# A change to a kernel

A Trainium2 kernel in raw Bass for eight cores. Each change is traced through the code before it is run; then its result is given, and at the end why.

## The inputs

From the reference program:

~~~python
D_MODEL = 1024
BATCH = 16
SEQ = 2048
DEPTH = 2
DEC_BATCH = 8
DEC_SEQ = 32
PAST_LEN = 2048
CHUNK = 64
W_ATTN = D_MODEL // 4
W_CONV = D_MODEL // 4
W_GMLP = D_MODEL // 4
W_POOL = D_MODEL // 4
MIX_WIDTH = W_ATTN + W_CONV + W_GMLP + W_POOL
HEAD_DIM = 64
N_Q_HEADS = W_ATTN // HEAD_DIM
N_KV_HEADS = 2
Q_PER_KV = N_Q_HEADS // N_KV_HEADS
KV_WIDTH = N_KV_HEADS * HEAD_DIM
WINDOW = 128
WINDOW_CHUNKS = WINDOW // CHUNK
ROPE_THETA = 500000.0
ROT_DIM = HEAD_DIM // 4
CONV_WIDTH = 3
GMLP_CHUNK = 128
GMLP_GROUPS = 4
GMLP_GROUP_DIM = W_GMLP // GMLP_GROUPS
POOL_WINDOWS = (2, 4, 8, 16)
POOL_GROUP_DIM = W_POOL // len(POOL_WINDOWS)
POOL_HIST = max(POOL_WINDOWS) - 1
D_FF = 2816
FFN_CONV_WIDTH = 3
NORM_EPS = 1e-6
PROJ_WIDTH = W_ATTN + 2 * KV_WIDTH + 3 * W_CONV + 2 * W_GMLP + W_POOL
kernel_name = 'hybrid_streaming_encoder_step'
def setup_inputs(seed: int = 0) -> dict:
    key = jax.random.key(seed)
    ks = jax.random.split(key, 24)
    f32 = jnp.float32
    def nrm(k, shape, s):
        return jax.random.normal(k, shape, f32) * s
    return {
        'x_prompt': nrm(ks[0], (BATCH, SEQ, D_MODEL), 1.0),
        'x_sample': nrm(ks[1], (DEC_BATCH, DEC_SEQ, D_MODEL), 1.0),
        'cache_attn_k': nrm(ks[2], (DEC_BATCH, DEPTH, WINDOW, N_KV_HEADS, HEAD_DIM), 1.0),
        'cache_attn_v': nrm(ks[3], (DEC_BATCH, DEPTH, WINDOW, N_KV_HEADS, HEAD_DIM), 1.0),
        'state_conv': nrm(ks[4], (DEC_BATCH, DEPTH, CONV_WIDTH - 1, W_CONV), 1.0),
        'state_pool': nrm(ks[5], (DEC_BATCH, DEPTH, POOL_HIST, W_POOL), 1.0),
        'state_ffn_conv': nrm(ks[6], (DEC_BATCH, DEPTH, FFN_CONV_WIDTH - 1, 2 * D_FF), 1.0),
        'g_mix': 1.0 + nrm(ks[7], (DEPTH, D_MODEL), 0.01),
        'w_in': nrm(ks[8], (DEPTH, D_MODEL, PROJ_WIDTH), D_MODEL ** -0.5),
        'attn_sink': nrm(ks[9], (DEPTH, N_Q_HEADS), 0.5),
        'conv_w': nrm(ks[10], (DEPTH, CONV_WIDTH, W_CONV), CONV_WIDTH ** -0.5),
        'gmlp_ln_g': 1.0 + nrm(ks[11], (DEPTH, W_GMLP), 0.01),
        'gmlp_ln_b': nrm(ks[12], (DEPTH, W_GMLP), 0.01),
        'gmlp_w': nrm(ks[13], (DEPTH, GMLP_GROUPS, GMLP_CHUNK, GMLP_CHUNK), GMLP_CHUNK ** -0.5),
        'gmlp_b': nrm(ks[14], (DEPTH, GMLP_GROUPS, GMLP_CHUNK), 0.01),
        'pool_w': nrm(ks[15], (DEPTH, len(POOL_WINDOWS), POOL_GROUP_DIM, POOL_GROUP_DIM), POOL_GROUP_DIM ** -0.5),
        'pool_scale': 1.0 + nrm(ks[16], (DEPTH, W_POOL), 0.01),
        'w_out': nrm(ks[17], (DEPTH, MIX_WIDTH, D_MODEL), MIX_WIDTH ** -0.5),
        'g_ffn': 1.0 + nrm(ks[18], (DEPTH, D_MODEL), 0.01),
        'w_up': nrm(ks[19], (DEPTH, D_MODEL, 2 * D_FF), D_MODEL ** -0.5),
        'ffn_conv_w': nrm(ks[20], (DEPTH, FFN_CONV_WIDTH, 2 * D_FF), FFN_CONV_WIDTH ** -0.5),
        'w_down': nrm(ks[21], (DEPTH, D_FF, D_MODEL), D_FF ** -0.5),
        'g_final': 1.0 + nrm(ks[22], (D_MODEL,), 0.01),
    }
~~~

## The kernel

This version passes the check below. Parts that the changes do not touch are left out, as marked.

~~~python
import numpy as np
from contextlib import ExitStack
import concourse.bass as bass
import concourse.mybir as mybir
from concourse.bass_utils import run_bass_kernel_spmd
F32 = mybir.dt.float32
BF16 = mybir.dt.bfloat16
AF = mybir.ActivationFunctionType
AX = mybir.AxisListType
ALU = mybir.AluOpType
NCORES = 8
D = 1024
# ... lines 13 to 22 left out
NUT = NJ
NDT = 16
NFT = NUT + NDT
NST = 16
# ... lines 27 to 38 left out
def _rope_tables(pos):
# ... lines 40 to 45 left out
    ct = np.ones((128, T), np.float32)
# ... lines 47 to 125 left out
    def inc(self, *key):
        self.n += self.step
        assert key not in self.val, key
        self.val[key] = self.n
        return self.sem, self.step
    def at(self, *key):
        return self.sem, 1 if self.known is None else self.known[key]
class Ring:
    def __init__(self, bufs):
        self.bufs, self.keys, self.place = bufs, [], {}
    def add(self, *key):
        self.place[key] = len(self.keys)
        self.keys.append(key)
    def buf(self, *key):
        return self.bufs[self.place[key] % len(self.bufs)]
    def slot(self, *key):
        return self.place[key] % len(self.bufs)
    def before(self, *key):
        n = self.place[key] - len(self.bufs)
        return self.keys[n] if n >= 0 else None
class Part:
    def __init__(self, i, x, m):
        u, l = CHAIN[i]
        self.i, self.x, self.u, self.l, self.sm, self.id = i, x, u, l, x == 1, (i, x)
# ... lines 150 to 159 left out
        self.xT = m["xT"][3 if sm else u % 3]
# ... lines 161 to 177 left out
        return [1] if self.first and qb == 0 else [0, 1]
    def col(self, base, i=0):
        return self.l * C_LAYER + base + i
def final_x(i):
# ... lines 182 to 194 stand in the diff
        parts = self.c.parts
        self.setup()
        for s in range(NST + 2):
            mp = parts[s] if s < NST else []
            fp = parts[s - 1] if 1 <= s <= NST else []
            op = parts[s - 2] if s >= 2 and CHAIN[s - 2][1] == 1 else []
            self.start(s, mp, fp)
            if s == 0:
                self.opening(mp)
                continue
# ... lines 205 to 212 stand in the diff
        for q in [q[0] for q in self.c.parts if q[0].u == p.u + 3 and q[0].l == 0]:
            self.x_load(q, c)
    def start(self, s, mp, fp):
        if mp:
            self.tables(mp[0])
    def opening(self, mp):
        main, samp = mp
        for k in range(4):
            self.norm_sq(main, "M", k)
            self.norm_sum(main, "M", k)
        self.norm_rs(main, "M")
# ... lines 224 to 226 left out
        for k in range(8):
            self.norm_hn(main, "M", k)
        self.proj_q(main, 0)
        self.proj_q(main, 1)
        self.proj_k(main)
        for k in range(4):
            self.norm_sq(samp, "M", k)
            self.norm_sum(samp, "M", k)
        self.norm_rs(samp, "M")
        self.conv(main, 0)
        for k in range(8):
            self.norm_hn(samp, "M", k)
        self.scores(main, 0)
        self.exps(main, 0)
        self.proj_q(samp, 0)
        self.proj_q(samp, 1)
        self.proj_k(samp)
# ... lines 244 to 252 left out
        self.proj_u(main, 0)
        self.proj_u(main, 1)
        self.gelu_u(main)
        for tb in range(4):
            self.value(main, tb)
        self.pool_in(main, 0)
        self.pool_in(main, 1)
        self.scores(main, 2)
        self.attend(main, 0)
        self.value_rs(main)
# ... lines 263 to 265 left out
        self.value_ln(main, 0)
        self.value_ln(main, 1)
# ... lines 268 to 273 left out
        self.value_ln(main, 2)
        self.value_ln(main, 3)
        self.pool_mean(main, 0)
# ... lines 277 to 280 left out
        self.pool_out(main, 0)
        self.pool_mean(main, 1)
        self.proj_u(samp, 0)
        self.proj_u(samp, 1)
        self.gelu_u(samp)
        self.attend(main, 3)
        self.back(main, 2)
        self.pool_out(main, 1)
        self.gate(main, 0)
        self.gate(main, 1)
        self.back(main, 3)
        self.gate(main, 2)
        self.gate(main, 3)
# ... lines 294 to 297 left out
        self.pool_in(samp, 0)
        self.pool_in(samp, 1)
# ... lines 300 to 302 left out
        self.value(samp, 0)
# ... lines 304 to 308 left out
        self.pool_mean(samp, 0)
        self.pool_mean(samp, 1)
        self.out(main, 3)
        self.norm_sq(main, "F", 1)
        self.norm_sum(main, "F", 0)
        self.value_rs(samp)
        self.value_ln(samp, 0)
        self.attend(samp, 0)
        self.pool_out(samp, 0)
        self.pool_out(samp, 1)
# ... lines 319 to 322 left out
        self.norm_sum(main, "F", 1)
        self.gate(samp, 0)
# ... lines 325 to 327 left out
        self.norm_sum(main, "F", 2)
        for c in range(4):
            self.out(samp, c)
        self.norm_sum(main, "F", 3)
# ... lines 332 to 337 left out
        for k in range(4):
            self.norm_sq(samp, "F", k)
            self.norm_sum(samp, "F", k)
# ... lines 341 to 346 left out
    def conv(self, p, hf):
        self.conv_h(p, hf)
        self.conv_c(p, hf)
        self.conv_b(p, hf)
    def f_next(self, s, t):
        n = (s - 1) * NFT + t
        for k in (n + 7, n + 3):
            if (k < WIDE) == (k == n + 7):
                self.f_load(1 + k // NFT, k % NFT)
    def slot_up(self, s, j, mp, fp, op):
# ... lines 357 to 362 stand in the diff
            self.f_next(s, j)
            self.up(fp[0], j)
            if s > 1 or j >= 4:
                self.f_store(s, j)
        if j == 1:
# ... lines 368 to 370 left out
        if op and 2 <= j < 10:
            self.fin_y(op[0], j - 2)
        if op and 3 <= j < 11:
            self.fin_store(op[0], j - 3)
        if len(op) > 1 and j == 3:
# ... lines 376 to 381 stand in the diff
        if s == 2 and j == 5:
            self.state_mix(mp[1])
# ... lines 384 to 389 stand in the diff
                self.norm_sq(p, "M", j - 4)
        if j == 9:
            self.norm_rs(main, "M")
        if 10 <= j < 14:
            self.norm_hn(main, "M", 2 * (j - 10))
            self.norm_hn(main, "M", 2 * (j - 10) + 1)
        if j == 13 and both:
            self.norm_rs(mp[1], "M")
            for k in range(8):
                self.norm_hn(mp[1], "M", k)
        for p in mp:
            if j == 14:
                self.proj_q(p, 0)
        for p in mp:
            if j == 14:
                self.proj_q(p, 1)
            if j == 15:
                self.proj_k(p)
        if both:
            if j in (17, 19):
                for p in mp:
                    self.conv_h(p, (j - 17) // 2)
                    self.conv_c(p, (j - 17) // 2)
                    self.conv_b(p, (j - 17) // 2)
        else:
            if j in (16, 18):
                self.conv_h(main, (j - 16) // 2)
                self.conv_c(main, (j - 16) // 2)
            if j in (17, 19):
                self.conv_b(main, (j - 17) // 2)
# ... lines 420 to 422 left out
        for p in mp:
            if j in (20, 21):
                self.proj_u(p, j - 20)
# ... lines 426 to 437 left out
    def slot_down(self, s, d, mp, fp):
        if mp and d == 14:
            self.norm_sum(mp[0], "F", 3)
            for k in range(4 * len(mp) - 4):
                self.norm_sum(mp[1], "F", k)
# ... lines 443 to 463 left out
                self.down(p, d)
                if p.last and d == 4:
                    self.state_save("f", p)
            self.f_store(s, NUT + d)
# ... lines 468 to 473 stand in the diff
        if s == 3 and d == 4:
            for k in range(8):
                self.x_load(self.c.parts[4][0], k)
        if d == 0:
            if both:
                self.state_save("k", mp[1])
            for p in mp:
                self.gelu_u(p)
            for tb in range(4):
                self.value(main, tb)
        if d == 2:
            self.value_rs(main)
# ... lines 486 to 490 left out
        if d == 1:
            self.pool_in(main, 0)
# ... lines 493 to 496 left out
        if d == 2:
            self.pool_in(main, 1)
# ... lines 499 to 502 left out
        if d == 2:
            self.value_ln(main, 0)
            self.value_ln(main, 1)
        if d == 3:
            self.value_ln(main, 2)
            self.value_ln(main, 3)
        if d == 4:
            self.pool_mean(main, 0)
        if d == 5:
            self.gate(main, 0)
            self.gate(main, 1)
            if both:
                self.pool_in(mp[1], 0)
                self.scores(mp[1], 0)
                self.exps(mp[1], 0)
        if d == 6:
            self.pool_out(main, 0)
            self.gate(main, 2)
            self.gate(main, 3)
            self.pool_mean(main, 1)
            if both:
                self.value(mp[1], 0)
# ... lines 525 to 527 left out
                self.pool_in(mp[1], 1)
        if d == 7:
            self.history(main)
            self.pool_out(main, 1)
            self.out(main, 0)
            if both:
                self.turn(mp[1], 0)
                self.pool_mean(mp[1], 0)
                self.m_load(s, 10)
                self.value_rs(mp[1])
                self.value_ln(mp[1], 0)
        if d == 8:
            if both:
                self.attend(mp[1], 0)
                self.pool_mean(mp[1], 1)
                self.pool_out(mp[1], 0)
            self.m_store(s, 8)
        if d == 9:
            if both:
                self.gate(mp[1], 0)
                self.pool_out(mp[1], 1)
# ... lines 549 to 566 left out
        if 11 <= d < 14:
            self.norm_sum(main, "F", d - 11)
# ... lines 569 to 576 left out
        if 0 <= d - 10 - len(mp) + 1 < 3 and s + 1 < NST:
            self.m_load(s + 1, d - 10 - len(mp) + 1)
        if d == 13 and both:
            for k in range(4):
                self.norm_sq(mp[1], "F", k)
    def norm_hn_all(self, p, kind):
        for k in range(8):
            self.norm_hn(p, kind, k)
# ... lines 585 to 590 stand in the diff
    def value(self, p, tb):
        if p.last and tb == p.nb - 1:
            self.c.ring["stg"].add("v", *p.id)
    def scores(self, p, qb):
        self.c.ring["Pn"].add(*p.id, qb)
        self.c.ring["ast"].add(*p.id, qb)
    def turn(self, p, qb):
        for hh in range(2):
            self.c.ring["PT"].add(*p.id, qb, hh)
    def attend(self, p, qb):
        self.c.ring["On"].add(*p.id, qb)
    def fin_sq(self, p, c):
        if c == 7:
            self.c.ring["sq"].add("Y", *p.id, 0)
class TensorE(Engine):
    BANKS = {"nf": [7], "sx": [7], "s": [4, 5, 6]}
    def __init__(self, e, c):
        super().__init__(e, c)
        self.freed = [()] * 8
        self.count = {"up": 0, "dn": 0, "nf": 0, "m": 0, "sx": 0, "s": 0}
        self.mixer = [4, 5, 6, 7]
    def bank(self, kind, key, *freed_by):
        ring = self.mixer if kind == "m" else self.pairs if kind == "up" else self.pairs[0:2] if kind == "dn" else self.BANKS[kind]
# ... lines 614 to 630 left out
    def norm_sum(self, p, kind, k):
        e, s = self.e, self.s
        if k == 0:
            self.bank("s" if kind == "F" and p.i == 0 and p.sm else "nf" if kind == "F" and not p.sm or p.id == (0, 1) else "m", ("norm", kind) + p.id, s.dve_norm.at(kind, *p.id, 7))
        b = self.m["ps"][self.c.bank[("norm", kind) + p.id]]
# ... lines 636 to 642 stand in the diff
        wt = self.c.m_tile(p.i, block // 2)
        b = self.bank("m", (name,) + p.id, freed)
        if not split:
            e.wait_ge(*self.s.dve_norm.at("M", *p.id, 7))
        for k in range(8):
            if split:
                e.wait_ge(*self.s.dve_norm.at("M", *p.id, k))
# ... lines 650 to 652 left out
    def proj_q(self, p, X):
        self.proj(p, "Q%d" % X, X, self.s.dve_mix.at("Q%d" % X, "shuf", *p.id), split=X == 0)
    def proj_k(self, p):
        self.proj(p, "K", 2, self.s.dve_mix.at("K", "shuf", *p.id))
    def conv_h(self, p, hf):
        self.proj(p, "H%d" % hf, 3 + 3 * hf, self.s.act_mix.at("H", hf, *p.id))
    def conv_c(self, p, hf):
        self.proj(p, "C%d" % hf, 4 + 3 * hf, self.s.dve_mix.at("C", hf, *p.id))
    def conv_b(self, p, hf):
        self.proj(p, "B%d" % hf, 5 + 3 * hf, self.s.dve_mix.at("B", hf, *p.id))
    def proj_u(self, p, hf):
        self.proj(p, "U%d" % hf, 9 + hf, self.s.act_mix.at("U", hf, *p.id))
    def value(self, p, tb):
# ... lines 666 to 673 left out
        for k in (0, 2, 1, 3, 4, 5, 6, 7):
            h = p.hnM[:, k, tb * 128:tb * 128 + nt]
            if k == 2:
                e.matmul(b[0:nt, 0:256], lhsT=h, rhs=wa[:, 1792:2048], start=False, stop=False)
                e.matmul(b[0:nt, 256:384], lhsT=h, rhs=wb[:, 0:128], start=False, stop=False)
                continue
# ... lines 680 to 682 left out
    def gate(self, p, tb):
# ... lines 684 to 698 left out
    def pool_in(self, p, hf):
        self.proj(p, "P%d" % hf, 14 + hf, self.s.act_mix.at("P", hf, *p.id))
    def pool_out(self, p, hf):
# ... lines 702 to 725 left out
    def turn(self, p, qb):
        e, s, nq = self.e, self.s, 2 * p.qw
        pn = self.c.ring["Pn"].buf(*p.id, qb)
# ... lines 729 to 739 left out
    def attend(self, p, qb):
# ... lines 741 to 748 left out
        for hh in range(2):
            e.wait_ge(*s.act_mix.at("T", *p.id, qb, hh))
            pt = self.c.ring["PT"].buf(*p.id, qb, hh)
# ... lines 752 to 756 left out
    def back(self, p, qb):
# ... lines 758 to 760 left out
        on = self.c.ring["On"].buf(*p.id, qb)
# ... lines 762 to 765 left out
    def out(self, p, c):
# ... lines 767 to 771 left out
        b = self.bank("m", ("wo",) + p.id + (c,), s.dve_x.at("wo", *p.id, c))
# ... lines 773 to 810 left out
    def down(self, p, d):
        if p.x:
            self.down_part(p, d, 0, HK // 2)
        self.down_part(p, d, HK // 2, HK).then_inc(*self.s.pe_ffn.inc("dn", *p.id, d))
    def down_part(self, p, d, k0, k1):
# ... lines 816 to 819 left out
        if half == 0 and k0 == 0:
            self.bank("dn", ("dn",) + p.id + (c,), s.dve_x.at("dn", *p.id, c))
        b = self.m["ps"][self.c.bank[("dn",) + p.id + (c,)]]
# ... lines 823 to 827 left out
    def fin_sum(self, p):
        e, s = self.e, self.s
        b = self.bank("m", ("norm", "Y") + p.id, s.dve_fin.at("y", *p.id, 7))
        e.wait_ge(*s.pool_fin.at("acc", *p.id, 7))
        e.matmul(b[:, 0:p.n], lhsT=self.m["ones"][:, :], rhs=self.c.ring["sq"].buf("Y", *p.id, 0)[:, 0:p.n], start=True, stop=True).then_inc(*s.pe_norm.inc("Y", *p.id, 0))
class ScalarE(Engine):
    def act(self, out, in_, func, **kw):
        return self.e.activation(out=out, in_=in_, func=func, **kw)
# ... lines 836 to 840 left out
    def norm_sq(self, p, kind, k):
        e, s, n = self.e, self.s, p.n
        hn = p.hnM if kind == "M" else p.hnF
        hv = hn[:].bitcast(F32)
        if k == 0 and p.prev:
            if kind == "M":
                e.wait_ge(*s.pe_mix.at("P1", *p.prev))
            else:
                e.wait_ge(*s.pe_ffn.at("up", *p.prev, NJ - 1, 1))
        if k >= 2:
            e.wait_ge(*s.pool_norm.at(kind, *p.id, k - 2))
        if k == 0 and kind == "M" and self.c.fin_in(p):
            e.wait_ge(*s.pool_fin.at("acc", *self.c.fin_in(p), 7))
        for z in range(2):
            i, c = 2 * (k % 2) + z, 2 * k + z
            if kind == "F":
                e.wait_ge(*s.dve_x.at("wo", *p.id, c))
            elif p.l == 1:
                e.wait_ge(*s.dve_x.at("dn", p.i - 2, p.x, c))
            else:
# ... lines 861 to 872 stand in the diff
    def proj_k(self, p):
        if p.last:
            e, s = self.e, self.s
            e.wait_ge(*s.dve_mix.at("K", "sum", *p.id))
            if p.same:
# ... lines 878 to 884 left out
    def conv_h(self, p, hf):
        e, s = self.e, self.s
        e.wait_ge(*s.pe_mix.at("H%d" % hf, *p.id))
        before = self.c.conv_before(p, hf)
        if before:
            e.wait_ge(*s.dve_mix.at("C", before[0], *before[1]))
        self.act(self.m["SC"][3][:, 0:p.n], self.ps("H%d" % hf, *p.id)[:, 0:p.n], AF.Copy).then_inc(*s.act_mix.inc("H", hf, *p.id))
    def gelu_u(self, p):
# ... lines 893 to 898 left out
    def value(self, p, tb):
# ... lines 900 to 913 left out
    def value_rs(self, p):
# ... lines 915 to 917 left out
        self.act(lnr[0:nt, 0:nb], self.m["mv"][0:nt, 0:nb, 1], AF.Ln, bias=self.m["colt"][0:nt, C_EPS:C_EPS + 1], scale=1.0).then_inc(*s.act_mix.inc("lnl", *p.id))
        e.wait_ge(*s.act_mix.at("lnl", *p.id))
        self.act(lnr[0:nt, 0:nb], lnr[0:nt, 0:nb], AF.Exp, scale=-0.5).then_inc(*s.act_mix.inc("lnr", *p.id))
    def pool_in(self, p, hf):
# ... lines 922 to 927 left out
    def pool_out(self, p, hf):
# ... lines 929 to 933 left out
        self.act(p.mixT[:, 6 + hf, 0:p.n], self.ps("W", hf, *p.id)[:, 0:p.n], AF.Identity, scale=self.m["colt"][:, k:k + 1]).then_inc(*s.act_mix.inc("W", hf, *p.id))
    def exps(self, p, qb):
        e, s, nq, ne = self.e, self.s, 2 * p.qw, len(p.eos)
        wins = p.windows(qb)
        stat, ring = self.c.ring["ast"].buf(*p.id, qb), self.c.ring["Pn"]
        pn = ring.buf(*p.id, qb)
        e.wait_ge(*s.dve_mix.at("neg", *p.id, qb))
        for hh in range(2):
# ... lines 942 to 945 left out
            self.act(st[0:nq, 0:ne, 0], st[0:nq, 0:ne, 1], AF.Exp, bias=self.m["colt"][0:nq, sc:sc + 1], scale=1.0).then_inc(*s.act_mix.inc("sink", *key))
            if ring.before(*p.id, qb):
                e.wait_ge(*s.pe_mix.at("T", *ring.before(*p.id, qb), hh))
            for eo in p.eos:
                w0, w1 = wins[eo]
                ins = self.act(pn[0:nq, eo, hh, w0:w1], bv[0:nq, eo, 0:w1 - w0], AF.Exp, bias=st[0:nq, eo, 1:2], scale=0.125, accum_out=st[0:nq, eo, 2:3])
            ins.then_inc(*s.act_mix.inc("S", *key))
    def turn(self, p, qb):
        e, s, nq = self.e, self.s, 2 * p.qw
        ring = self.c.ring["PT"]
        for hh in range(2):
            key = p.id + (qb, hh)
            pt = ring.buf(*key)
            e.wait_ge(*s.pe_mix.at("T", *key))
            if ring.before(*key):
                e.wait_ge(*s.pe_mix.at("O", *ring.before(*key)[:3]))
# ... lines 962 to 973 left out
    def up(self, p, j):
        e, s, m, n = self.e, self.s, self.m, p.n
        cc, ct = self.c.ring[p.cc], self.c.ring[p.ct1]
        c = cc.buf(*p.id, j)
        if cc.before(*p.id, j):
            e.wait_ge(*s.pool_ffn.at("act", *cc.before(*p.id, j)))
        for h in range(2):
# ... lines 981 to 985 left out
            self.act(c[:, h, 0:n], self.up_ps(p, j, h)[:, 0:n], AF.Identity, scale=m["colt"][:, k:k + 1]).then_inc(*s.act_ffn.inc("c", *p.id, j, h))
        if ct.before(*p.id, j):
            e.wait_ge(*s.pool_ffn.at("sum", *ct.before(*p.id, j)))
        k = p.col(C_FCW) + (NJ + j) * 3 + 1
        self.act(ct.buf(*p.id, j)[:, 0:n - 1], self.up_ps(p, j, 1)[:, 0:n - 1], AF.Identity, scale=m["colt"][:, k:k + 1]).then_inc(*s.act_ffn.inc("t1", *p.id, j))
        if j > 0:
            self.up_tail(p, j - 1)
    def up_tail(self, p, j):
        e, s, n = self.e, self.s, p.n
        c = self.c.ring[p.cc].buf(*p.id, j)
# ... lines 996 to 1000 left out
            e.wait_ge(*s.pool_ffn.at("halo", *p.id, j))
        self.act(c[:, 0, 0:n], c[:, 0, 0:n], AF.Silu).then_inc(*s.act_ffn.inc("silu", *p.id, j))
    def fin_sq(self, p, c):
        e, s = self.e, self.s
# ... lines 1005 to 1013 stand in the diff
        e.wait_ge(*s.pe_norm.at("Y", *p.id, 0))
        self.act(b[:, 0:n], b[:, 0:n], AF.Ln, bias=self.m["colt"][:, C_EPS:C_EPS + 1], scale=1.0).then_inc(*s.act_fin.inc("ln", *p.id))
        e.wait_ge(*s.act_fin.at("ln", *p.id))
        self.act(b[:, 0:n], b[:, 0:n], AF.Exp, scale=-0.5).then_inc(*s.act_fin.inc("rs", *p.id))
class VectorE(Engine):
# ... lines 1019 to 1023 left out
    def setup(self):
        e, s, m = self.e, self.s, self.m
        e.memset(m["ones"][:], 1.0).then_inc(*s.dve_mix.inc("ones"))
# ... lines 1027 to 1031 left out
    def halo(self, p):
# ... lines 1033 to 1046 left out
        e.wait_ge(*s.dve_ffn.at("h1", *p.id))
        e.tensor_tensor(out=p.hcon[:, :, :, 0], in0=p.hcon[:, :, :, 0], in1=m["htmp"][:], op=ALU.add).then_inc(*s.dve_ffn.inc("hcon", *p.id))
    def norm_hn(self, p, kind, c):
        e, s, m, n = self.e, self.s, self.m, p.n
        hn = p.hnM if kind == "M" else p.hnF
# ... lines 1052 to 1057 stand in the diff
        b = self.ps(name, *p.id)
        a0, a1 = m["SC"][0], m["SC"][1]
        if self.c.rope_before(name, p):
            e.wait_ge(*s.dve_mix.at(*self.c.rope_before(name, p)))
        e.wait_ge(*s.pe_mix.at(name, *p.id))
# ... lines 1063 to 1070 left out
        return e.tensor_tensor(out=dst, in0=a0, in1=a1, op=ALU.add)
    def proj_q(self, p, X):
# ... lines 1073 to 1085 left out
    def proj_k(self, p):
# ... lines 1087 to 1093 left out
        else:
            if p.i > 0:
                e.wait_ge(*s.dve_mix.at("pooled", 1, p.i - 1, final_x(p.i - 1)))
            if p.x and self.c.part(p.i, 0).last:
# ... lines 1098 to 1100 left out
    def conv_c(self, p, hf):
# ... lines 1102 to 1121 left out
        e.scalar_tensor_tensor(out=sc4[:, 0:n], in0=pp[:, hf, 14:14 + n], scalar=w[1], in1=sc4[:, 0:n], op0=ALU.mult, op1=ALU.add).then_inc(*s.dve_mix.inc("c1", *key))
        e.wait_ge(*s.dve_mix.at("c1", *key))
        e.scalar_tensor_tensor(out=sc4[:, 0:n], in0=pp[:, hf, 13:13 + n], scalar=w[0], in1=sc4[:, 0:n], op0=ALU.mult, op1=ALU.add).then_inc(*s.dve_mix.inc("c0", *key))
# ... lines 1125 to 1128 left out
    def conv_b(self, p, hf):
# ... lines 1130 to 1135 left out
    def value(self, p, tb):
        e, s, m, nt = self.e, self.s, self.m, p.nt
        if p.last and tb == p.nb - 1:
            ring = self.c.ring["stg"]
            e.wait_ge(*s.pe_mix.at("V", *p.id, tb))
            if ring.before("v", *p.id):
                e.wait_ge(*s.st_stg[ring.slot("v", *p.id)].at(*ring.before("v", *p.id)))
            e.wait_ge(*s.act_mix.at("V", *p.id, tb))
            e.tensor_copy(out=ring.buf("v", *p.id)[0:nt, :], in_=self.ps("V", *p.id, tb)[0:nt, 0:128]).then_inc(*s.dve_state.inc("v", *p.id))
# ... lines 1145 to 1148 left out
    def value_rs(self, p):
# ... lines 1150 to 1153 left out
    def value_ln(self, p, tb):
# ... lines 1155 to 1158 left out
        if p.sm:
            lnb = m["bct"][0:nt, 256:512]
            e.wait_ge(*s.pool_mix.at("lng", *p.id, tb))
            e.tensor_tensor(out=gv, in0=gv, in1=lnb, op=ALU.add).then_inc(*s.dve_mix.inc("lnb", *p.id, tb))
    def gate(self, p, tb):
# ... lines 1164 to 1171 left out
    def pool_in(self, p, hf):
# ... lines 1173 to 1182 left out
    def pool_mean(self, p, hf):
# ... lines 1184 to 1201 left out
    def scores(self, p, qb):
# ... lines 1203 to 1205 left out
        ring = self.c.ring["ast"]
        st = ring.buf(*p.id, qb)
        if ring.before(*p.id, qb):
            e.wait_ge(*s.dve_mix.at("On", *ring.before(*p.id, qb)))
# ... lines 1210 to 1222 left out
    def softmax(self, p, qb):
        e, s, nq, ne = self.e, self.s, 2 * p.qw, len(p.eos)
        st = self.c.ring["ast"].buf(*p.id, qb)
        e.wait_ge(*s.act_mix.at("S", *p.id, qb, 1))
        e.tensor_tensor(out=st[0:nq, :, 0:ne, 3], in0=st[0:nq, :, 0:ne, 2], in1=st[0:nq, :, 0:ne, 0], op=ALU.add).then_inc(*s.dve_mix.inc("den", *p.id, qb))
        e.wait_ge(*s.dve_mix.at("den", *p.id, qb))
        e.reciprocal(out=st[0:nq, :, 0:ne, 3], in_=st[0:nq, :, 0:ne, 3]).then_inc(*s.dve_mix.inc("inv", *p.id, qb))
    def attend(self, p, qb):
        e, s, nq, ne = self.e, self.s, 2 * p.qw, len(p.eos)
        ring = self.c.ring["On"]
        st = self.c.ring["ast"].buf(*p.id, qb)
        if ring.before(*p.id, qb):
            e.wait_ge(*s.pe_mix.at("OT", *ring.before(*p.id, qb)))
# ... lines 1236 to 1239 left out
        e.tensor_tensor(out=ring.buf(*p.id, qb)[0:nq, 0:ne], in0=ov[0:nq, 0:ne], in1=inv, op=ALU.mult).then_inc(*s.dve_mix.inc("On", *p.id, qb))
# ... lines 1241 to 1257 left out
    def out(self, p, c):
        e, s, n = self.e, self.s, p.n
        e.wait_ge(*s.pe_mix.at("wo", *p.id, c))
        e.tensor_tensor(out=p.xT[:, c, 0:n], in0=self.ps("wo", *p.id, c)[:, 0:n], in1=p.xT[:, c, 0:n], op=ALU.add).then_inc(*s.dve_x.inc("wo", *p.id, c))
    def up(self, p, j):
        e, s, m, n = self.e, self.s, self.m, p.n
        c = self.c.ring[p.cc].buf(*p.id, j)
# ... lines 1265 to 1271 left out
        e.scalar_tensor_tensor(out=c[:, 0, 1:n], in0=b0[:, 0:n - 1], scalar=tap[:, 0, j, 1:2], in1=c[:, 0, 1:n], op0=ALU.mult, op1=ALU.add).then_inc(*s.dve_ffn.inc("tap1", *p.id, j))
        e.wait_ge(*s.dve_ffn.at("tap1", *p.id, j))
        e.scalar_tensor_tensor(out=c[:, 0, 2:n], in0=b0[:, 0:n - 2], scalar=tap[:, 0, j, 0:1], in1=c[:, 0, 2:n], op0=ALU.mult, op1=ALU.add).then_inc(*s.dve_ffn.inc("taps", *p.id, j, 0))
        e.wait_ge(*s.act_ffn.at("t1", *p.id, j))
        e.scalar_tensor_tensor(out=c[:, 1, 2:n], in0=b1[:, 0:n - 2], scalar=tap[:, 1, j, 0:1], in1=c[:, 1, 2:n], op0=ALU.mult, op1=ALU.add).then_inc(*s.dve_ffn.inc("taps", *p.id, j, 1))
# ... lines 1277 to 1282 left out
        if p.sm:
            e.wait_ge(*s.dve_ffn.at("taps", *p.id, j, 1))
            e.tensor_tensor(out=c[:, :, 0:2], in0=c[:, :, 0:2], in1=p.hcon[:, :, j, :], op=ALU.add).then_inc(*s.dve_ffn.inc("hadd", *p.id, j))
    def down(self, p, d):
        if d % 2:
            e, s, n, c = self.e, self.s, p.n, d // 2
            e.wait_ge(*s.pe_ffn.at("dn", *p.id, d))
            e.tensor_tensor(out=p.xT[:, c, 0:n], in0=self.ps("dn", *p.id, c)[:, 0:n], in1=p.xT[:, c, 0:n], op=ALU.add).then_inc(*s.dve_x.inc("dn", *p.id, c))
    def fin_y(self, p, c):
        e, s, m, n = self.e, self.s, self.m, p.n
        if c == 0:
            e.wait_ge(*s.act_fin.at("rs", *p.id))
        e.scalar_tensor_tensor(out=p.xT[:, c, 0:n], in0=p.xT[:, c, 0:n], scalar=m["colt"][:, C_GFIN + c:C_GFIN + c + 1], in1=self.ps("norm", "Y", *p.id)[:, 0:n], op0=ALU.mult, op1=ALU.mult).then_inc(*s.dve_fin.inc("y", *p.id, c))
class GpSimd(Engine):
    def fin_sq(self, p, c):
        if c == 0:
# ... lines 1299 to 1305 stand in the diff
        if c == 7 and ring.before("Y", *p.id, 0):
# ... lines 1307 to 1313 stand in the diff
    def done(self, sig, *key):
        self.last = sig, key
        return sig.inc(*key)
    def settle(self):
        sig, key = self.last
        self.e.wait_ge(*sig.at(*key))
    def whole(self):
        if self.last and self.last[1][0] == "win" and self.last[1][-1] == "end":
            self.settle()
    def setup(self):
        e, s, m, c = self.e, self.s, self.m, self.c
        e.wait_ge(*c.x_landed(c.parts[0][0], 3))
# ... lines 1326 to 1352 left out
    def f_load(self, s, t):
        c = self.c
        if s > NST or not cast(s - 1):
# ... lines 1356 to 1361 left out
    def norm_sq(self, p, kind, k):
        e, s, n = self.e, self.s, p.n
        ring = self.c.ring["sq"]
        hv = (p.hnM if kind == "M" else p.hnF)[:].bitcast(F32)
        v = [hv[:, 2 * i:2 * i + 2, :].rearrange("p a b -> p (a b)") for i in (2 * (k % 2), 2 * (k % 2) + 1)]
        if ring.before(kind, *p.id, k):
            e.wait_ge(*s.pe_norm.at(*ring.before(kind, *p.id, k)))
        e.wait_ge(*s.act_norm.at("sq", kind, *p.id, 2 * k + 1))
        self.whole()
        self.add(ring.buf(kind, *p.id, k)[:, 0:n], v[0][:, 0:n], v[1][:, 0:n]).then_inc(*self.done(s.pool_norm, kind, *p.id, k))
    def value_ln(self, p, tb):
# ... lines 1373 to 1378 left out
        self.whole()
        self.add(gv, gv, lng, ALU.mult).then_inc(*self.done(s.pool_mix, "lng", *p.id, tb))
        if p.sm:
            e.wait_ge(*s.dve_mix.at("lnb", *p.id, tb))
            e.tensor_copy(out=vb[0:nt, :], in_=gv).then_inc(*self.done(s.pool_mix, "vln", *p.id, tb))
        else:
            e.wait_ge(*s.pool_mix.at("lng", *p.id, tb))
            self.add(vb[0:nt, :], gv, lnb).then_inc(*self.done(s.pool_mix, "vln", *p.id, tb))
    def pool_in(self, p, hf):
# ... lines 1388 to 1393 left out
        if hf == 0:
# ... lines 1395 to 1397 left out
            else:
                kx = (p.i, final_x(p.i))
                e.wait_ge(*s.dve_mix.at("K", "sum" if self.c.part(*kx).last else "k", *kx))
# ... lines 1401 to 1403 left out
            self.add(s2[HI, 1:W], pp[HI, hf, 1:W], pp[HI, hf, 0:W - 1]).then_inc(*self.done(s.pool_mix, "win", *key, 2))
            self.settle()
            self.add(SC[0][LO, 1:W], pp[LO, hf, 1:W], pp[LO, hf, 0:W - 1]).then_inc(*self.done(s.pool_mix, "win", *key, 1))
            e.wait_ge(*s.pool_mix.at("win", *key, 1))
            self.add(SC[0][HI, 3:W], s2[HI, 3:W], s2[HI, 1:W - 2]).then_inc(*self.done(s.pool_mix, "win", *key, "end"))
        else:
            if p.x:
                e.wait_ge(*s.dve_mix.at("pooled", 1, p.i, 0))
            else:
                e.wait_ge(*s.dve_mix.at("B", 1, p.i, final_x(p.i)))
                for kx in [(p.i, x) for x in range(final_x(p.i) + 1) if self.c.part(p.i, x).last]:
# ... lines 1415 to 1417 left out
            self.whole()
            self.add(s2[:, 1:W], pp[:, hf, 1:W], pp[:, hf, 0:W - 1]).then_inc(*self.done(s.pool_mix, "win", *key, 2))
            e.wait_ge(*s.pool_mix.at("win", *key, 2))
            self.add(s4[:, 3:W], s2[:, 3:W], s2[:, 1:W - 2]).then_inc(*self.done(s.pool_mix, "win", *key, 4))
            e.wait_ge(*s.pool_mix.at("win", *key, 4))
            self.add(s8[HI, 7:W], s4[HI, 7:W], s4[HI, 3:W - 4]).then_inc(*self.done(s.pool_mix, "win", *key, 8))
            e.wait_ge(*s.pool_mix.at("win", *key, 8))
            self.add(SC[2][LO, 7:W], s4[LO, 7:W], s4[LO, 3:W - 4]).then_inc(*self.done(s.pool_mix, "win", *key, 9))
            e.wait_ge(*s.pool_mix.at("win", *key, 9))
            self.add(SC[2][HI, 15:W], s8[HI, 15:W], s8[HI, 7:W - 8]).then_inc(*self.done(s.pool_mix, "win", *key, "end"))
    def up(self, p, j):
        e, s, n = self.e, self.s, p.n
        c = self.c.ring[p.cc].buf(*p.id, j)
        t1 = self.c.ring[p.ct1].buf(*p.id, j)
# ... lines 1432 to 1434 left out
        self.whole()
        if not p.first and not p.sm:
            if j == 0:
                e.wait_ge(*s.dve_ffn.at("hcon", *p.id))
            self.add(c[:, :, 0:2], c[:, :, 0:2], p.hcon[:, :, j, :]).then_inc(*self.done(s.pool_ffn, "halo", *p.id, j))
            e.wait_ge(*s.pool_ffn.at("halo", *p.id, j))
        e.wait_ge(*s.act_ffn.at("t1", *p.id, j))
        self.add(c[:, 1, 1:n], c[:, 1, 1:n], t1[:, 0:n - 1]).then_inc(*self.done(s.pool_ffn, "sum", *p.id, j))
        if j > 0:
            self.up_tail(p, j - 1)
    def up_tail(self, p, j):
        e, s, n = self.e, self.s, p.n
        c = self.c.ring[p.cc].buf(*p.id, j)
        if j == 0 and p.prev:
            e.wait_ge(*s.pe_ffn.at("dn", *p.prev, NDT - 1))
# ... lines 1450 to 1453 left out
        self.whole()
        self.add(p.act[:, j, 0:n], c[:, 0, 0:n], c[:, 1, 0:n], ALU.mult).then_inc(*self.done(s.pool_ffn, "act", *p.id, j))
class SyncE(Engine):
# ... lines 1457 to 1462 left out
    def x_load(self, p, k):
# ... lines 1464 to 1469 left out
        self.e.dma_start(out=p.xT[:, k, :], in_=c.d["x_p"][p.b][p.t0 // U][:, k, :]).then_inc(*self.s.ld_x[p.u % 3][k].inc(p.u, k))
    def tables(self, p):
# ... lines 1472 to 1479 left out
        if p.i == 0:
            for name, src in (("tsc", c.d["tab_s"][0]), ("tss", c.d["tab_s"][1])):
                e.dma_start(out=m[name][:], in_=src).then_inc(*s.ld_const.inc(name))
            e.dma_start(out=m["xT"][3][:], in_=c.d["x_s"]).then_inc(*s.ld_const.inc("xs"))
# ... lines 1484 to 1492 left out
    def proj_k(self, p):
# ... lines 1494 to 1498 left out
    def state_save(self, kind, p):
        e, s, m, d = self.e, self.s, self.m, self.c.d
        dst = d["o_s" + self.STATE[kind]][0][p.l] if p.sm else d["o_p" + self.STATE[kind]][p.b][p.l]
        if kind == "v":
            ring = self.c.ring["stg"]
            e.wait_ge(*s.dve_state.at("v", *p.id))
            e.dma_start(out=dst, in_=ring.buf("v", *p.id)[0:p.nt, :]).then_inc(*s.st_stg[ring.slot("v", *p.id)].inc("v", *p.id))
# ... lines 1506 to 1521 left out
    def value_ln(self, p, tb):
# ... lines 1523 to 1548 left out
    def f_load(self, s, t):
        c = self.c
        if s > NST or cast(s - 1):
# ... lines 1552 to 1566 left out
    def fin_store(self, p, c):
        e, s, d = self.e, self.s, self.c.d
        e.wait_ge(*s.dve_fin.at("y", *p.id, c))
        if p.sm:
            e.dma_start(out=d["y_s"][0], in_=p.xT[:]).then_inc(*s.st_ys.inc(*p.id))
            return
        e.dma_start(out=d["y_p"][p.b][p.t0 // U][:, c, :], in_=p.xT[:, c, :]).then_inc(*s.st_y[c].inc(p.u))
    def end(self):
        e, s = self.e, self.s
        for done in s.st_y + s.st_stg + [s.st_state[k] for k in ("k", "c", "p", "f")]:
            e.wait_ge(done.sem, done.n)
# ... lines 1578 to 1581 left out
class Context:
    def __init__(self, m, d, s):
        self.m, self.d, self.s, self.bank = m, d, s, {}
        self.parts = [[Part(i, x, m) for x in range(final_x(i) + 1)] for i in range(NST)]
        self.ring = {"sq": Ring(m["sq"]), "cc": Ring(m["cc"]), "ct": Ring(m["ct"]), "ccs": Ring(m["ccs"]), "cts": Ring(m["cts"]), "stg": Ring(m["stg"]),
                     "Pn": Ring(m["Pn"]), "On": Ring(m["On"]), "ast": Ring(m["ast"]), "PT": Ring(m["PT"])}
        self.mring = [(0, k) for k in (0, 1, 2)] + [(i, k) for i in range(1, NST) for k in range(NMT)]
        wide = [m["xT"][2][:, 2 * q:2 * q + 2, :].rearrange("p a b -> p (a b)").bitcast(BF16) for q in range(4)]
        self.fbuf = m["wF"] + wide
        self.mat = {k: n for n, k in enumerate(self.mring)}
    def part(self, i, x):
# ... lines 1593 to 1599 stand in the diff
        return i == 0 and 3 <= k < 7
    def m_in_act(self, i, k):
        return i == 0 and k >= 7
    def m_tile(self, i, k):
        if self.m_in_f(i, k):
# ... lines 1605 to 1624 left out
    def m_done(self, i, k):
# ... lines 1626 to 1630 left out
        return s.pe_mix.at({0: "Q1", 1: "H0", 2: "B0", 3: "C1", 4: "U0", 7: "P1"}[k], *y)
    def m_free(self, i, k):
        if i == 0:
            return []
        before = self.mring[self.mat[i, k] - 3]
        return [self.m_done(*before)] + ([self.m_st(*before).at("m", *before)] if cast(before[0]) else [])
# ... lines 1637 to 1657 left out
    def f_done(self, n):
        i, k = 1 + n // NFT, n % NFT
        y = (i - 1, final_x(i - 1))
        done = self.s.pe_ffn.at("up", *y, k, 1) if k < NUT else self.s.pe_ffn.at("dn", *y, k - NUT)
        return [done] + ([self.f_st(i, k).at("f", i, k)] if cast(i - 1) else [])
    def rope_before(self, name, p):
        order = [(n, q) for n in ("Q0", "Q1", "K") for q in self.parts[p.i]] if p.i else [(n, q) for q in self.parts[0] for n in ("Q0", "Q1", "K")]
        at = order.index((name, p))
# ... lines 1666 to 1677 left out
    def fin_in(self, p):
        if p.i >= 2 and CHAIN[p.i - 2][1] == 1:
            return (p.i - 2, 0)
        return None
# ... lines 1682 to 1691 left out
def emit(known):
    nc = bass.Bass("TRN2", target_bir_lowering=False)
    def din(name, shape):
        return nc.dram_tensor(name, list(shape), F32, kind="ExternalInput").ap()
    def dout(name, shape):
        return nc.dram_tensor(name, list(shape), F32, kind="ExternalOutput").ap()
# ... lines 1698 to 1710 left out
    with ExitStack() as es:
# ... lines 1712 to 1715 left out
        def ring(name, n, shape, dt=F32):
            return [sb(f"{name}{i}", shape, dt) for i in range(n)]
        m = {
            "xT": ring("xT", 3, (128, 8, U)) + [sb("xTs", (128, 8, DEC_SEQ))],
# ... lines 1720 to 1730 left out
            "sq": ring("sq", 2, (128, U), BF16),
# ... lines 1732 to 1762 left out
            "ones": sb("ones_bf", (128, 128), BF16),
# ... lines 1764 to 1779 left out
        s.pe_mix, s.pe_ffn, s.pe_norm = (signal(n) for n in ("pemix", "peffn", "penorm"))
        s.act_mix, s.act_ffn, s.act_norm, s.act_fin = (signal(n) for n in ("actmix", "actffn", "actnorm", "actfin"))
        s.dve_mix, s.dve_ffn, s.dve_norm, s.dve_fin, s.dve_state, s.dve_x = (signal(n) for n in ("dvemix", "dveffn", "dvenorm", "dvefin", "dvestate", "dvex"))
        s.pool_mix, s.pool_ffn, s.pool_norm, s.pool_fin = (signal(n) for n in ("poolmix", "poolffn", "poolnorm", "poolfin"))
# ... lines 1784 to 1806 left out
    def inc(self, *key):
        return self.of[key if len(key) > 1 else key[0]].inc(*key)
    def at(self, *key):
        return self.of[key if len(key) > 1 else key[0]].at(*key)
# ... lines 1811 to 1853 left out
~~~

## The check

Each version is built for the chip and then run in the instruction-level simulator with its race detector on. The run must end, and the outputs must be finite and agree with the reference within bounds. A version can fail by a data race, a semaphore race, a deadlock, NaN or inf, wrong values, a read of memory that it has not written, or a refusal by the build. The simulator fills memory that was never written with NaN and refuses most reads of bytes that still belong to an earlier tile.

## Change 1, to the kernel above

~~~diff
--- before.py
+++ after.py
@@ -182,13 +182,17 @@
     return 1 if i in (0, 2) else 0
 def cast(i):
     return i in (0, 2)
+def early(p):
+    return p.x == 0 and p.i >= 2 and p.i != 4
+def sums(p, kind):
+    return 1 if kind == "M" and early(p) else 4
 class Engine:
     def __init__(self, e, c):
         self.e, self.c, self.m, self.s = e, c, c.m, c.s
     def piece(self, *a):
         return None
     setup = fin_sq = fin_sum = fin_rs = fin_y = fin_store = x_load = state_mix = state_ffn = state_save = norm_sq = norm_sum = norm_rs = norm_hn = tables = piece
-    proj_q = proj_k = conv_h = conv_c = conv_b = proj_u = gelu_u = value = value_rs = value_ln = gate = pool_in = pool_mean = pool_out = piece
+    norm_acc = proj_q = proj_k = conv_h = conv_c = conv_b = proj_u = gelu_u = value = value_rs = value_ln = gate = pool_in = pool_mean = pool_out = piece
     scores = exps = softmax = turn = attend = back = history = out = up = up_tail = halo = down_first = down = piece
     opening_stores = first_tiles = m_load = f_load = f_store = m_store = end = piece
     def program(self):
@@ -205,8 +209,6 @@
             for j in range(NJ):
                 self.slot_up(s, j, mp, fp, op)
             for d in range(NDT):
-                if op and d % 2 == 0:
-                    self.x_next(op[0], d // 2)
                 self.slot_down(s, d, mp, fp)
         self.end()
     def x_next(self, p, c):
@@ -357,6 +359,8 @@
         if j == 0:
             for p in op:
                 self.fin_sq(p, 7)
+            if mp and early(mp[0]):
+                self.norm_acc(mp[0], 7)
         if fp:
             if len(fp) > 1 and j:
                 self.up(fp[1], j - 1)
@@ -376,6 +380,8 @@
             for c in range(8):
                 self.fin_y(op[1], c)
             self.fin_store(op[1], 7)
+        if op and 11 <= j < 19:
+            self.x_next(op[0], j - 11)
         if not mp:
             return
         main, both = mp[0], len(mp) > 1
@@ -384,6 +390,10 @@
         if j < 3:
             self.m_store(s, j)
         for p in mp:
+            if early(p):
+                if j == 8:
+                    self.norm_sum(p, "M", 0)
+                continue
             if 6 <= j < 10:
                 self.norm_sum(p, "M", j - 6)
             if 4 <= j < 8:
@@ -468,6 +478,10 @@
         if fp and fp[0].l == 1 and d % 2 and d >= 3:
             for p in fp:
                 self.fin_sq(p, (d - 3) // 2)
+        if s + 1 < NST and early(self.c.part(s + 1, 0)):
+            q = self.c.part(s + 1, 0)
+            if d >= 2 and d % 2 == q.l:
+                self.norm_acc(q, (d - 2 - q.l) // 2)
         if not mp:
             return
         main, both = mp[0], len(mp) > 1
@@ -585,6 +599,9 @@
 class Places(Engine):
     def norm_sq(self, p, kind, k):
         self.c.ring["sq"].add(kind, *p.id, k)
+    def norm_acc(self, p, c):
+        if c == 7:
+            self.c.ring["sq"].add("M", *p.id, 0)
     def up(self, p, j):
         self.c.ring[p.cc].add(*p.id, j)
         self.c.ring[p.ct1].add(*p.id, j)
@@ -636,7 +653,7 @@
         if p.i == 0 and k == 0:
             e.wait_ge(*s.dve_mix.at("ones"))
         e.wait_ge(*s.pool_norm.at(kind, *p.id, k))
-        e.matmul(b[:, 0:p.n], lhsT=self.m["ones"][:, :], rhs=self.c.ring["sq"].buf(kind, *p.id, k)[:, 0:p.n], start=k == 0, stop=k == 3).then_inc(*s.pe_norm.inc(kind, *p.id, k))
+        e.matmul(b[:, 0:p.n], lhsT=self.m["ones"][:, :], rhs=self.c.ring["sq"].buf(kind, *p.id, k)[:, 0:p.n], start=k == 0, stop=k == sums(p, kind) - 1).then_inc(*s.pe_norm.inc(kind, *p.id, k))
     def proj(self, p, name, block, freed, split=False):
         e, n = self.e, p.n
         e.wait_ge(*self.c.m_landed(p.i, block // 2))
@@ -861,12 +878,23 @@
                 e.wait_ge(*self.c.x_landed(p, c))
             v = hv[:, 2 * i:2 * i + 2, :].rearrange("p a b -> p (a b)")
             self.act(v[:, 0:n], p.xT[:, c, 0:n], AF.Square).then_inc(*s.act_norm.inc("sq", kind, *p.id, c))
+    def norm_acc(self, p, c):
+        e, s, n = self.e, self.s, p.n
+        if c == 0:
+            e.wait_ge(*s.pe_mix.at("P1", p.i - 1, 0))
+        if c >= 2:
+            e.wait_ge(*s.pool_norm.at("acc", *p.id, c - 1))
+        if p.l == 1:
+            e.wait_ge(*s.dve_x.at("dn", p.i - 2, 0, c))
+        else:
+            e.wait_ge(*self.c.x_landed(p, c))
+        self.act(self.c.part_of(p, 2 if c else 3), p.xT[:, c, 0:n], AF.Square).then_inc(*s.act_norm.inc("sq", "M", *p.id, c))
     def norm_rs(self, p, kind):
         e, s, n = self.e, self.s, p.n
         b = self.ps("norm", kind, *p.id)
         if p.i == 0 and p.x == 0 and kind == "M":
             e.wait_ge(*s.ld_const.at("colt"))
-        e.wait_ge(*s.pe_norm.at(kind, *p.id, 3))
+        e.wait_ge(*s.pe_norm.at(kind, *p.id, sums(p, kind) - 1))
         self.act(b[:, 0:n], b[:, 0:n], AF.Ln, bias=self.m["colt"][:, C_EPS:C_EPS + 1], scale=1.0 / D).then_inc(*s.act_norm.inc("ln", kind, *p.id))
         e.wait_ge(*s.act_norm.at("ln", kind, *p.id))
         self.act(b[:, 0:n], b[:, 0:n], AF.Exp, scale=-0.5).then_inc(*s.act_norm.inc("rs", kind, *p.id))
@@ -1005,9 +1033,9 @@
         if c == 0:
             e.wait_ge(*s.pe_mix.at("P1", *(p.id if p.sm else (min(p.i + 1, NST - 1), 0))))
         if c >= 2:
-            e.wait_ge(*s.pool_fin.at("acc", *p.id, max(c - 2, 1)))
+            e.wait_ge(*s.pool_fin.at("acc", *p.id, c - 1))
         e.wait_ge(*s.dve_x.at("dn", *p.id, c))
-        self.act(self.c.fin_part(p, c % 2), p.xT[:, c, 0:p.n], AF.Square, scale=D ** -0.5).then_inc(*s.act_fin.inc("sq", *p.id, c))
+        self.act(self.c.part_of(p, 0 if c else 1), p.xT[:, c, 0:p.n], AF.Square, scale=D ** -0.5).then_inc(*s.act_fin.inc("sq", *p.id, c))
     def fin_rs(self, p):
         e, s, n = self.e, self.s, p.n
         b = self.ps("norm", "Y", *p.id)
@@ -1052,6 +1080,8 @@
         k = p.col(C_GMIX if kind == "M" else C_GFFN, c)
         if c == 0:
             e.wait_ge(*s.act_norm.at("rs", kind, *p.id))
+            if kind == "M" and early(p) and self.c.fin_in(p):
+                e.wait_ge(*s.pool_fin.at("acc", *self.c.fin_in(p), 7))
         e.scalar_tensor_tensor(out=hn[:, c, 0:n], in0=p.xT[:, c, 0:n], scalar=m["colt"][:, k:k + 1], in1=self.ps("norm", kind, *p.id)[:, 0:n], op0=ALU.mult, op1=ALU.mult).then_inc(*s.dve_norm.inc(kind, *p.id, c))
     def rope(self, p, name, dst, split):
         e, s, m, n = self.e, self.s, self.m, p.n
@@ -1299,7 +1329,7 @@
             return
         e, s, n = self.e, self.s, p.n
         ring = self.c.ring["sq"]
-        acc = self.c.fin_part(p, 2)
+        acc = self.c.part_of(p, 1)
         e.wait_ge(*s.act_fin.at("sq", *p.id, c))
         if c > 1:
             e.wait_ge(*s.pool_fin.at("acc", *p.id, c - 1))
@@ -1307,7 +1337,23 @@
             e.wait_ge(*s.pe_norm.at(*ring.before("Y", *p.id, 0)))
         self.whole()
         out = ring.buf("Y", *p.id, 0)[:, 0:n] if c == 7 else acc
-        self.add(out, self.c.fin_part(p, 0) if c == 1 else acc, self.c.fin_part(p, c % 2)).then_inc(*self.done(s.pool_fin, "acc", *p.id, c))
+        self.add(out, acc, self.c.part_of(p, 0)).then_inc(*self.done(s.pool_fin, "acc", *p.id, c))
+    def norm_acc(self, p, c):
+        if c == 0:
+            return
+        e, s, n = self.e, self.s, p.n
+        ring = self.c.ring["sq"]
+        acc = self.c.part_of(p, 3)
+        e.wait_ge(*s.act_norm.at("sq", "M", *p.id, c))
+        if c > 1:
+            e.wait_ge(*s.pool_norm.at("acc", *p.id, c - 1))
+        if c == 7 and ring.before("M", *p.id, 0):
+            e.wait_ge(*s.pe_norm.at(*ring.before("M", *p.id, 0)))
+        self.whole()
+        if c < 7:
+            self.add(acc, acc, self.c.part_of(p, 2)).then_inc(*self.done(s.pool_norm, "acc", *p.id, c))
+        else:
+            self.add(ring.buf("M", *p.id, 0)[:, 0:n], acc, self.c.part_of(p, 2)).then_inc(*self.done(s.pool_norm, "M", *p.id, 0))
     def add(self, out, a, b, op=ALU.add):
         return self.e.tensor_tensor(out=out, in0=a, in1=b, op=op)
     last = None
@@ -1593,7 +1639,7 @@
         return self.parts[i][x]
     def x_landed(self, p, k):
         return self.s.ld_const.at("xs") if p.sm else self.s.ld_x[p.u % 3][k].at(p.u, k)
-    def fin_part(self, p, z):
+    def part_of(self, p, z):
         hv = self.parts[0][p.x].hnM[:].bitcast(F32)
         return hv[:, 2 * z:2 * z + 2, :].rearrange("p a b -> p (a b)")[:, 0:p.n]
     def m_in_f(self, i, k):
~~~

### Trace

1. The hunks in order.
- New `early(p)`: x == 0, i >= 2, i != 4. `sums` gives 1 matmul for an early M norm, otherwise 4.
- `norm_acc` joins the stubs.
- `x_next` leaves the down loop and goes to up slots j = 11..18.
- Slot j = 0 gains `norm_acc(mp[0], 7)`.
- An early part skips `norm_sq` and sums once, at j = 8.
- The down slots gain `norm_acc(q, 0..6)` for part s+1.
- `Places` adds one `sq` entry per early part, at c == 7.
- PE `stop` and the ACT `norm_rs` wait follow `sums`.
- ACT `norm_acc` squares into hnM regions 3 and 2.
- `fin_sq` uses regions 1 and 0, with its wait moved to c-1.
- DVE `norm_hn` gains a wait on fin `acc` 7.
- Pool `fin_sq` folds into region 1, and Pool `norm_acc` folds into region 3 and then into an `sq` buffer.
- `fin_part` is renamed `part_of`.

2. Do the regions overlap? hnM viewed as F32 gives U/2 floats per k-chunk. Region z covers chunks 2z and 2z+1, so z = 0..3 tile the buffer exactly. Fin has 0 and 1, and norm_acc has 2 and 3. These are disjoint for x = 0.

3. Fin folding. ACT c=0 writes region 1 and c=1 writes region 0. Pool c=1 waits for `sq` 1, a later count of the same semaphore, then does acc = region 1 + region 0. ACT c=2 waits for `acc` 1 before rewriting region 0. A middle trip, c=4, waits for `acc` 3. At c=7 ACT waits for `acc` 6, and Pool writes `sq`. Every reuse has its wait.

4. Norm_acc folding. ACT c=0 writes region 3, behind `pe_mix.at("P1", p.i - 1, 0)`. c=1 writes region 2. From c=2 on, ACT waits for `pool_norm.at("acc", ..., c - 1)`. Pool c=7 increments key ("M", *p.id, 0), and that is the key `norm_sum` k=0 waits for. Both operands are F32 in SBUF, which GpSimd may access. `norm_hn` overwrites hnM only after `rs`, which follows the PE sum, which follows Pool's c=7. It also waits for fin `acc` 7. This is ordered.

5. Is x ready? For l = 1, part s+1 needs dn of part s-1. dn c is issued at d = 2c+1, and norm_acc c comes at d = 2c+3, with c=7 at the next j=0. The l = 0 loads were moved to j = 11..18, after `fin_store` at j = 3..10 and before d = 2. The waits in `x_load` stand in lines left out (1464 to 1469), so they are not judged.

6. For l = 0 the first ACT piece stands at d = 2, ahead of `self.pool_in(main, 1)` in the same slot. It waits for PE's P1. Could PE, ahead of P1, need ACT work that is issued after this wait? Lines 486 to 490 and 493 to 496, which may hold attention pieces, are left out. The question stays open. It would arise only where the next early part has l = 0. For l = 1 the piece stands at d = 3, past P1 in both programs.

7. Next is the `sq` ring. It has two buffers: `"sq": ring("sq", 2, ...)`. `Ring.before` returns the entry two places back. The question is whether an early part's single entry is released before a later entry needs its buffer.

8. The case with samples is s = 2. `final_x(2)` is 1, so mp = [(2,0), (2,1)]. `early((2,0))` is true, and (2,1) has x = 1, so it is false. `CHAIN[0]` has l = 0 (the samples' l = 0 pass comes first, and `p.l == 1` reads dn of i-2), so op is empty at s = 2 and no Y entry comes between.
Entries in program order:
- j=0: `norm_acc(mp[0], 7)` adds M(2,0),0 at place n.
- j=4: `norm_sq(samp, 0)` adds M(2,1),0 at n+1.
- j=5: `norm_sq(samp, 1)` adds M(2,1),1 at n+2.
- j=6 and j=7 add k = 2 and 3 at n+3 and n+4.
The F entries are added in the down slots. So `before("M",2,1,1)` is ("M",2,0,0).

9. Pool at j=5 executes `e.wait_ge(*s.pe_norm.at(*ring.before(kind, *p.id, k)))`, which waits for pe_norm of ("M",2,0,0). That increment comes from `norm_sum(main, "M", 0)`, which the diff places under `if j == 8`.

10. PE program order at s = 2, from the loop over mp:
- j=6: main is early and continues. samp does `norm_sum(samp, 0)`, whose data Pool has produced if place n-1 was freed. It increments pe_norm, say to v.
- j=7: `norm_sum(samp, 1)` executes `e.wait_ge(*s.pool_norm.at(kind, *p.id, k))` for ("M",2,1,1). It would give v+1.
- j=8: `norm_sum(main, 0)` would give v+2, and `norm_sum(samp, 2)` v+3.
Pool's wait is for v+2, and pe_norm stands at v.

11. Is there any way out? Pool does not issue the add for M(2,1),1 until pe_norm reaches v+2. PE does not pass its j=7 wait until that add completes. The matmul that gives v+2 is behind that wait on the same in-order PE stream; the TensorE reorder window pulls only LDWEIGHTS ahead, and matmuls keep program order, as the Trainium skill's TensorE page states. No other engine increments pe_norm. The cycle closes on every schedule.

12. Before the change, main's four entries and samp's four alternated in the same order on Pool and PE (main k, samp k). Samp k=1's buffer was freed by samp k=0, summed one slot earlier. The new order gives Pool main, samp 0, samp 1, but PE samp 0, samp 1, main. That inversion, with two buffers, is the fault.

13. Does anything fail earlier? Up to s = 1 the new code is only norm_acc c = 0..6 for part 2 at d = 3..15. Its waits are P1 of (1,0), dn of (0,0), and its own chain, all issued earlier in program order. At s = 2, j=0, Pool's c=7 waits for the entry at n-2, an F sum of step 1 issued by d = 15. No race shows there.

14. Weighing. The PE and Pool cycle at s = 2, slots j = 5 to 8, depends only on printed lines and is certain. The possible ACT/PE block at d = 2 needs a next part with l = 0, first at s = 4 since part 4 is excluded, so it comes later and is unproved. The forecast is that the run stops with Pool waiting for pe_norm of ("M",2,0,0) and PE waiting for pool_norm of ("M",2,1,1).

Verdict before the run: it deadlocks (chance of passing: 3 in 100).

### Result

The version deadlocked.

~~~text
DeadlockException: Deadlock detected!
simulate(): machine quiescent with 5 timeline(s) still parked — deadlock:
  Core 0: PL waits for PE, PE waits for PL.
  Core 0: PL is stuck at I-34213 (EventSemaphore, just before kernel.py:1358): penorm (Sem102) is 25 and must be >= 27. PE I-2704 (Matmult, kernel.py:656) would add 1, but comes 1 instruction after I-2703, where PE is stuck; 88 more instructions would add to it.
  Core 0: PE is stuck at I-2703 (EventSemaphore, just before kernel.py:656): poolnorm (Sem115) is 32 and must be >= 33. PL I-34215 (TensorTensor, kernel.py:1358) would add 1, but comes 2 instructions after I-34213, where PL is stuck; 150 more instructions would add to it.
  Core 0: DVE is stuck at I-27108 (EventSemaphore, just before kernel.py:1302): actffn (Sem104) is 206 and must be >= 208. ACT I-20487 (Activation, kernel.py:852) would add 1, but comes 1 instruction after I-20486, where ACT is stuck; 1377 more instructions would add to it.
  Core 0: ACT is stuck at I-20486 (EventSemaphore, just before kernel.py:852): poolffn (Sem114) is 105 and must be >= 106. PL I-34217 (TensorTensor, kernel.py:1358) would add 1, but comes 4 instructions after I-34213, where PL is stuck; 950 more instructions would add to it.
  Core 0: SP is stuck at I-38506 (EventSemaphore, just before kernel.py:1604): peffn (Sem101) is 134 and must be >= 136. PE I-2714 (Matmult, kernel.py:816) would add 1, but comes 11 instructions after I-2703, where PE is stuck; 929 more instructions would add to it.
~~~

## Trying a fix

Steps 8 to 12 found this: PL waits for penorm 27, which I-2704, the sum of M(2,0), gives at j = 8, while PE at I-2703 waits for poolnorm 33. A repair must make PE sum main before the sample's k = 0; slot 6 restores that order.

~~~diff
--- before.py
+++ after.py
@@ -392,5 +392,5 @@
         for p in mp:
             if early(p):
-                if j == 8:
+                if j == 6:
                     self.norm_sum(p, "M", 0)
                 continue
~~~

At j = 6 the loop over mp now sums main first, as count 25, then the sample's k = 0 as 26. Pool's wait for main becomes 25, and its input was issued at j = 0. The first M sum again takes its mixer bank at j = 6, as before the change. The open risk is step 6: an ACT wait for P1 at d = 2 when the next early part has l = 0, first at s = 4. Chance of passing: 77 in 100.

The patched version passed the check.

The patched version passed in the simulator and was not run on a chip. It cures the fault and keeps the single sum; only the two slots' delay of that sum is given up. The try says "which I-2704, the sum of M(2,0), gives": I-2704 is samp k = 1, count 26, and the main sum is count 27. "Must make PE sum main before the sample's k = 0" asks too much: before k = 1 is enough.

## Why change 1 failed

The code decides this: `sq` has two buffers, `before` names the entry two places back, and each engine runs its stream in order. PE must therefore reach the sum that frees a buffer before it waits for an add that needs that buffer. Before the change, main and samp entries alternated alike on both engines, which protected these lines. A chip would hang too, since these are real semaphore waits on in-order streams (not run).

The trace in hindsight. The forecast was right and by the true cause. Steps 8 to 11 decided it, and they hold: the trace's v is 25 and its v+2 is 27. Step 5 left the `x_load` waits unjudged and step 6 left an ACT/PE block at d = 2 open, both on left-out lines. The patched version has the same lines there and passes, so neither blocks nor races in that simulator run; it settles nothing more about a chip.

To carry over. When a change adds, merges or moves entries of a shared buffer ring, or moves a consumer that frees them, list the order in which the producer takes slots and the order in which the consumer frees them, including the other part's entries, and compare the two against the ring's depth.
